# Hybrid layer: two self-attentions, gates, cross attention and squared-ReLU MLP

A Trainium2 kernel in raw Bass, and a series of changes to it. Each change is traced through the code, then its result is given.

The kernel runs one hybrid layer: projections, softmax attention with a distance bias (`mo_`), a second attention built from a softplus (`sb_`), gates, cross attention and a squared-ReLU MLP. Weight chunks after the first arrive by DMA in `raw`; the scalar engine writes the high part `w_hi`, the vector engine the low part `w_lo`, and the tensor engine adds three products per tile. The attention loop takes four head pairs: for each, the tensor engine makes two gate tiles in banks 0 and 1, finishes the `SB_Z` sums in banks 4 and 5, transposes `mo_u` into the two `MO_PT` banks, 6 and 0, and accumulates the attended values in bank 7. Each engine runs its own instruction stream, and every handover of a buffer or PSUM bank between engines rests on a semaphore count.

## The inputs

The reference program's inputs, by name, type and shape:

~~~text
x: float32 [1, 256, 1024]
mem: float32 [1, 256, 1024]
g_mix: float32 [1, 1024]
w_in: float32 [1, 1024, 5120]
w_br_moba: float32 [1, 512, 1024]
w_br_sb: float32 [1, 512, 1024]
w_out: float32 [1, 1024, 1024]
g_cross: float32 [1, 1024]
g_mem: float32 [1, 1024]
w_xq: float32 [1, 1024, 512]
w_xkv: float32 [1, 1024, 1024]
w_xo: float32 [1, 512, 1024]
g_mlp: float32 [1, 1024]
w_up: float32 [1, 1024, 4096]
w_down: float32 [1, 4096, 1024]
g_final: float32 [1024]
~~~

## The kernel

This version passes the check below. Parts that the changes do not touch are left out, as marked.

~~~python
import concourse.bass as bass
from concourse import mybir
from contextlib import ExitStack
P = 128
def weight_chunks(width, xw, d, ff):
    qkv, at = 3 * width, {}
    cols = [("w_in", 0, 8, base + 256 * j, 256) for base in (0, qkv) for j in range(4)]
    cols += [("w_in", 4 * j, 4, base, 512) for base in (2 * width, qkv + 2 * width) for j in range(2)]
    at["gate"] = len(cols)
    cols += [("w_in", 0, 8, 2 * qkv + 256 * j, 256) for j in range(2 * d // 256)]
    mem_k = [("w_xkv", 0, 8, 256 * j, 256) for j in range(2)]
    mem_v = [("w_xkv", 4 * j, 4, xw, 512) for j in range(2)]
    at["mem_k0"] = len(cols)
    cols += [mem_k[0]]
    at["branch"] = len(cols)
    cols += [(w, 0, 4, 512 * n, 512) for n in range(2) for w in ("w_br_moba", "w_br_sb")]
    at["out"] = len(cols)
    cols += [("w_out", 2 * j, 2, 0, 1024) for j in range(4)]
    at["mem_k1"], at["mem_v0"], at["xq"], at["mem_v1"] = (len(cols) + j for j in (0, 1, 2, 4))
    cols += [mem_k[1], mem_v[0]] + [("w_xq", 0, 8, 256 * j, 256) for j in range(2)] + [mem_v[1]]
    at["xo"] = len(cols)
    cols += [("w_xo", 2 * j, 2, 0, 1024) for j in range(2)]
# ... lines 23 to 31 left out
def hybrid_layer(nc, x, head0, head, chunk1, chunk2, mem, memT, g_final, weights, ff, out):
    fp32, f32r = mybir.dt.float32, mybir.dt.float32r
    ACT, ALU = mybir.ActivationFunctionType, mybir.AluOpType
    AX = mybir.AxisListType.X
    SEQ, D = x.shape[1], x.shape[2]
    TOK = SEQ // P
    KT = D // P
    HEADS, DH = 8, 64
    WIDTH = HEADS * DH
    XH, XDH = 4, 128
    XW = XH * XDH
    RING, RAW = 4, 6
    CH = 2048
    PAIRS = ff // (2 * P)
    EPS, NEG = 1e-6, -1e30
# ... lines 47 to 49 left out
    MK = [at_chunk["mem_k0"], at_chunk["mem_k1"]]
    MV = [at_chunk["mem_v0"], at_chunk["mem_v1"]]
    LAST = len(chunks) - 1
    BODY = 12
    PER = BODY // 2
    ITERS = (PAIRS - 4) // PER
# ... lines 56 to 58 left out
    def up_chunk(u):
        return UP0 + max(2 * u - 1, 0)
    def down_chunk(u):
        return min(UP0 + 2 * u + 2, LAST)
# ... lines 63 to 66 left out
    H = 512
    GAINS = 32
    PIECES = [(0, k, k + 1) for k in range(KT)] + [(1, k, k + 2) for k in range(0, 8, 2)] + [(2, 0, 4), (2, 4, 8)]
    def piece_no(i):
        return sum(k1 < KT for _, _, k1 in PIECES[:i + 1])
    ctx = ExitStack()
    with ctx:
# ... lines 74 to 83 left out
        def sb(name, shape, dt=fp32, over=None):
            return place(name, shape, dt, over)[0]
        def skip_to(place_in_512):
            at[0] += (place_in_512 - at[0]) % 512
        def by_tokens(name, step, place_in_512):
            skip_to(place_in_512)
            return place(name, [P, KT, SEQ + step // 4], f32r)
        def sem(name):
            return ctx.enter_context(nc.semaphore(name))
# ... lines 93 to 151 left out
        HEAD = KT * 2 * SEQ
        head_all = sb("head_all", [P, HEAD + GAINS], over=o - 4 * HEAD)
        gT = head_all[:, HEAD:HEAD + GAINS]
        def head_tile(k):
            return head_all[:, 2 * SEQ * (KT - 1 - k):2 * SEQ * (KT - k)]
        ident = sb("ident", [P, P])
        neg_ones_r = sb("neg_ones_r", [P, P], f32r)
        neg_ones = neg_ones_r[:, :].bitcast(fp32)
# ... lines 160 to 168 left out
        var = sb("var", [P, 5, 2])
        rstd = sb("rstd", [P, 5, 2])
        mo_max = sb("mo_max", [P, 4])
        mo_nmax = sb("mo_nmax", [P, 4])
        mo_sum = sb("mo_sum", [P, 4])
        mo_rsum = sb("mo_rsum", [P, 4])
        x3_ms = sb("x3_ms", [P, TOK, 2])
        x3_part = sb("x3_part", [P, TOK])
        x_scale = sb("x_scale", [P, 2])
        x_max = sb("x_max", [P, XH, 2])
        x_bias = sb("x_bias", [P, XH, 2])
        x_sum = sb("x_sum", [P, XH, 2])
        x_rsum = sb("x_rsum", [P, XH, 2])
        assert at[0] <= nc.sbuf_usable_end
        X, MEM, X1, X2, X3 = range(5)
        G_MIX, G_CROSS, G_MEM, G_MLP = range(0, 32, 8)
        banks = ctx.enter_context(nc.psum_tensor("bank", [P, 8, 512], fp32))
        bank = [banks[:, i, :] for i in range(8)]
        MO_S, MO_PT, SB_Z, ATT_O = (2, 3), (6, 0), (4, 5), 7
        WARM_UP = 8
        V_BANKS, MV_BANKS, X_S, X_PT = ((0, 1), (6, 7)), (5, 2), (0, 1, 3, 6), (7, 4, 3, 6)
        X_ROW_BANK, MEM_ROW_BANK = 7, 1
        P3, P4, P5, P2, P1, P6, P7 = 1, 2, 3, 5, 4, 6, 7
        X3_BANKS = (P4, P5, P2, P3)
        def UP_BANK(u):
            return 1 if u == 1 else 0
        x_in = [sem(f"x_in{t}") for t in range(TOK)]
        raw_in = [sem(f"raw_in{s}") for s in range(RAW)]
        head_arrived = [sem(f"head_arrived{k}") for k in range(KT - 1)] + [raw_in[0]]
        piece_in = [sem(f"piece_in{i}") for i in range(len(PIECES))]
        piece_hi, piece_lo = sem("piece_hi"), sem("piece_lo")
        diag_ready, row_done, row_ready = sem("diag_ready"), sem("row_done"), sem("row_ready")
        memT_in, mem_in, gfin_in = sem("memT_in"), sem("mem_in"), sem("gfin_in")
        stored = sem("stored")
        ident_ready, masks_ready, alibi_ready = sem("ident_ready"), sem("masks_ready"), sem("alibi_ready")
        zeros_ready = sem("zeros_ready")
        pool_step, dve_step = sem("pool_step"), sem("dve_step")
        w_hi_ready, w_lo_ready, w_used = sem("w_hi_ready"), sem("w_lo_ready"), sem("w_used")
        half_ready, sumsq_act, sumsq_dve = sem("half_ready"), sem("sumsq_act"), sem("sumsq_dve")
        rstd_ready = sem("rstd_ready")
        NAMES = {X: "x", MEM: "mem", X1: "x1", X2: "x2"}
        transposed = {n: sem(f"{NAMES[n]}_transposed") for n in (X1, X2)}
        hi_done = {n: sem(f"{s}_hi_done") for n, s in NAMES.items()}
        lo_done = {n: sem(f"{s}_lo_done") for n, s in NAMES.items()}
        qk_evac, v_evac, gate_evac = sem("qk_evac"), sem("v_evac"), sem("gate_evac")
        mo_s, mo_biased, mo_exp, mo_normed = sem("mo_s"), sem("mo_biased"), sem("mo_exp"), sem("mo_normed")
        mo_t, mo_pt = sem("mo_t"), sem("mo_pt")
        sb_z, sb_abs, sb_e, sb_ln = sem("sb_z"), sem("sb_abs"), sem("sb_e"), sem("sb_ln")
        sb_raw, sp_hi_done, sp_lo_done, sb_c = sem("sb_raw"), sem("sp_hi_done"), sem("sp_lo_done"), sem("sb_c")
        sb_exp, sb_av = sem("sb_exp"), sem("sb_av")
        att_hi, att_lo = sem("att_hi"), sem("att_lo")
        sig_ready = sem("sig_ready")
        mixed, mix_hi, mix_lo = sem("mixed"), sem("mix_hi"), sem("mix_lo")
# ... lines 222 to 235 left out
        def _(sp):
            def load(c, slot, used=None):
                if used is not None:
                    sp.wait_ge(w_used, used)
                sp.dma_start(raw[:, slot, :], weights[bass.ds(c, 1), :, :].rearrange("c p n -> (c p) n"))\
                    .then_inc(raw_in[slot], 16)
            def load_piece(i):
                c, k0, k1 = PIECES[i]
                cols = slice(k0 * 256, k1 * 256)
                src = (chunk1, chunk2)[c - 1][k0 // (k1 - k0)]
                sp.dma_start(raw[:, c, cols], src).then_inc(raw_in[c] if k1 == KT else piece_in[i], 16)
            sp.dma_start(head_all[:, HEAD - 2 * SEQ:HEAD + GAINS], head0).then_inc(head_arrived[0], 16)
            for k in range(1, KT):
# ... lines 249 to 266 left out
            sp.wait_ge(x_av, XH)
            sp.dma_start(gfin[:, :], g_final.rearrange("(a d) -> a d", a=1).to_broadcast([P, D])).then_inc(gfin_in, 16)
            for t in range(TOK):
                sp.wait_ge(fin, t + 1)
# ... lines 271 to 275 left out
        def _(pool):
            steps = [0]
            def step(ins):
                steps[0] += 1
                ins.then_inc(pool_step, 1)
                pool.wait_ge(pool_step, steps[0])
# ... lines 282 to 285 left out
            def rsqrt(n, t0=0, t1=TOK):
                step(nc.gpsimd.tensor_scalar(var[:, n, t0:t1], stat[:, n, t0:t1], 1.0 / D, EPS, ALU.mult, ALU.add))
                nc.gpsimd.tensor_tensor(rstd[:, n, t0:t1], var[:, n, t0:t1], half[:, t0:t1], ALU.pow)\
                    .then_inc(rstd_ready, 1)
# ... lines 290 to 296 left out
            step(nc.gpsimd.memset(future_r[:, :, :].bitcast(fp32), 0.0))
            step(nc.gpsimd.affine_select(out=future_r[:, :, :], in_=future_r[:, :, :].bitcast(fp32),
                                         compare_op=ALU.is_gt, fill=NEG, base=0, pattern=[[0, 2], [1, P]],
                                         channel_multiplier=-1))
            nc.gpsimd.tensor_copy(ident_r[:, :], ident[:, :]).then_inc(masks_ready, 1)
            step(nc.gpsimd.iota(alibi[:, 0, :], pattern=[[1, SEQ]], base=-P, channel_multiplier=-1,
                                allow_small_or_imprecise_dtypes=True))
            for h in range(HEADS - 1, -1, -1):
                step(nc.gpsimd.tensor_scalar(alibi[:, h, :], alibi[:, 0, :], 2.0 ** (-8.0 * (h + 1) / HEADS), 0.0,
                                             ALU.mult, ALU.add))
            for h in range(HEADS):
                last = nc.gpsimd.affine_select(out=alibi[:, h, :], in_=alibi[:, h, :], compare_op=ALU.is_ge, fill=NEG,
                                               base=P, pattern=[[-1, SEQ]], channel_multiplier=1)
# ... lines 310 to 312 left out
            pool.wait_ge(sumsq_dve, 3)
            rsqrt(X1)
            for t in range(TOK):
                pool.wait_ge(sumsq_act, 2 * t + 2)
                nc.gpsimd.tensor_scalar(x3_part[:, t:t + 1], x3_ms[:, t, 0:1], EPS, 0.0, ALU.add, ALU.add)\
                    .then_inc(x3_parted, 1)
                pool.wait_ge(x3_mean, t + 1)
                nc.gpsimd.tensor_tensor(rstd[:, X3, t:t + 1], var[:, X3, t:t + 1], half[:, 0:1], ALU.pow)\
                    .then_inc(rstd_ready, 1)
        T_AT = {X1: [(b, m) for b in (0, 1, 6, 7) for m in range(2)],
                X2: [(0, 0), (1, 0), (7, 0), (4, 0), (2, 0), (2, 1), (3, 0), (3, 1)]}
        def t_tile(n, k):
            b, m = T_AT[n][k]
            return bank[b][:, SEQ * m:SEQ * m + SEQ]
        def bank_full(n, k):
            return 1 + max(j for j in range(KT) if T_AT[n][j][0] == T_AT[n][k][0])
        def flat(t):
            return t.rearrange("p b t -> p (b t)")
        def sb_weights(p):
            return sb_aT1 if p == 1 else sb_aT
        @block.scalar
        def _(act):
            copy = nc.scalar.activation
            nc.scalar.preload_act_table_set("natural_log_exp_and_others")
            def split_hi(slot, rslot, arrived, used):
                act.wait_ge(raw_in[rslot], arrived)
                if used is not None:
                    act.wait_ge(w_used, used)
                copy(w_hi[:, slot, :], raw[:, rslot, :], ACT.Copy).then_inc(w_hi_ready, 1)
            def split(c):
                split_hi(c % RING, c % RAW, 16 * (c // RAW + 1), c - RING + 1 if c >= RING else None)
            def high_T(n, k, dst, g):
                act.wait_ge(transposed[n], bank_full(n, k))
                copy(dst[:, k, :], t_tile(n, k), ACT.Copy, scale=gT[:, g + k:g + k + 1]).then_inc(hi_done[n], 1)
            def high_in(n, k, dst, whole, g):
                copy(dst[:, k, :], whole[:, k, :], ACT.Copy, scale=gT[:, g + k:g + k + 1])\
                    .then_inc(hi_done[n], 1)
            def split_piece(i):
                c, k0, k1 = PIECES[i]
                cols = slice(k0 * 256, k1 * 256)
                act.wait_ge(raw_in[c] if k1 == KT else piece_in[i], 16)
                copy(w_hi[:, c, cols], raw[:, c, cols], ACT.Copy)\
                    .then_inc(w_hi_ready if k1 == KT else piece_hi, 1)
            for k in range(KT):
                act.wait_ge(head_arrived[k], 16)
                copy(hT_hi[:, k, :], head_tile(k)[:, 0:SEQ], ACT.Copy, scale=gT[:, G_MIX + k:G_MIX + k + 1])\
                    .then_inc(hi_done[X], 1)
                copy(w_hi[:, 0, k * SEQ:k * SEQ + SEQ], head_tile(k)[:, SEQ:2 * SEQ], ACT.Copy)\
                    .then_inc(w_hi_ready if k == KT - 1 else piece_hi, 1)
            for i in range(KT, len(PIECES)):
                split_piece(i)
# ... lines 364 to 369 left out
            def v_out(b):
                act.wait_ge(w_used, 10 + 2 * b)
                for t in range(TOK):
                    copy(v_tok[:, t, b * WIDTH:(b + 1) * WIDTH], bank[V_BANKS[b][t]][:, :], ACT.Copy,
                         scale=rstd[:, X, t:t + 1]).then_inc(v_evac, 1)
            def att_high(p):
                act.wait_ge(sb_av, p + 1)
                copy(aT_hi[:, p:p + 5:4, :], bank[ATT_O].rearrange("p (b q) -> p b q", b=2), ACT.Copy)\
                    .then_inc(att_hi, 1)
            def softplus_exp(p):
                act.wait_ge(sb_z, p + 1)
                if p:
                    act.wait_ge(sb_c, p)
                copy(sb_t[:, :, :], banks[:, SB_Z[0]:SB_Z[1] + 1, 0:384], ACT.Abs).then_inc(sb_abs, 1)
                act.wait_ge(sb_abs, p + 1)
                copy(sb_t[:, :, :], sb_t[:, :, :], ACT.Exp, scale=-1.0).then_inc(sb_e, 1)
# ... lines 386 to 407 left out
            for p in range(HEADS // 2):
# ... lines 409 to 411 left out
                if p >= 2:
                    act.wait_ge(sb_av, 2 * p - 3)
                copy(sb_weights(p)[:, :, :], banks[:, SB_Z[0]:SB_Z[1] + 1, 0:384], ACT.Exp).then_inc(sb_exp, 1)
                split(GATE0 + 2 * p + 4)
                if p:
# ... lines 417 to 420 left out
            att_high(HEADS // 2 - 1)
            act.wait_ge(gate_evac, 8)
            for n in range(2):
                for b in range(2):
# ... lines 425 to 466 left out
            def arrived(c, i):
                act.wait_ge(raw_in[c % RAW], 16 * (BODY // RAW) * i + 16 * (c // RAW + 1))
            def high_up(u, i=0):
                c = up_chunk(u)
                arrived(c, i)
                act.wait_ge(w_used, BODY * i + (c - RING + 1))
                copy(w_hi[:, c % RING, :], raw[:, c % RAW, :], ACT.Copy).then_inc(up_hi, 1)
# ... lines 474 to 483 left out
            def high_t24(u, i=0):
                act.wait_ge(t_made, 3 * PER * i + (3 * u + 3))
                copy(t_hi[:, u % 2, 2 * H:4 * H], t_sum[:, u % 2, 2 * H:4 * H], ACT.Copy).then_inc(t24_hi, 1)
            def square_relu(u, i=0):
# ... lines 488 to 492 left out
                copy(forms[:, 0:4 * P], relu[:, :], ACT.Square).then_inc(u_sq, 1)
            def high_forms(u, i=0, made=3, upto=8):
                act.wait_ge(s_made, 3 * PER * i + (3 * u + made))
                first = P if upto == 8 else 0
                copy(f_hi[:, u % 2, first:upto * P], forms[:, first:upto * P], ACT.Copy).then_inc(f_hi_done, 1)
            def mlp_step(u, i=0):
                if u > 1:
                    high_forms(u - 1, i)
                high_t13(u, i)
                high_down(u, i)
                square_relu(u, i)
                high_t24(u, i)
                high_up(u + 2, i)
# ... lines 506 to 546 left out
        def _(dve):
            steps = [0]
            def step(ins):
                steps[0] += 1
                ins.then_inc(dve_step, 1)
                dve.wait_ge(dve_step, steps[0])
            sub = ALU.subtract
            def low(dst, whole, high):
                return nc.vector.tensor_tensor(dst, whole, high.bitcast(fp32), sub)
            def split_lo(slot, rslot, hi):
                dve.wait_ge(w_hi_ready, hi)
                low(w_lo[:, rslot, :], raw[:, rslot, :], w_hi[:, slot, :]).then_inc(w_lo_ready, 1)
            def split(c):
                split_lo(c % RING, c % RAW, c + 1)
            def low_T(n, k, hi, lo, g):
                dve.wait_ge(hi_done[n], bank_full(n, k))
                nc.vector.scalar_tensor_tensor(lo[:, k, :], t_tile(n, k), gT[:, g + k:g + k + 1],
                                               hi[:, k, :].bitcast(fp32), ALU.mult, sub).then_inc(lo_done[n], 1)
            def sum_squares(scratch, src, n, t):
                return nc.vector.tensor_tensor_reduce(out=scratch, in0=src, in1=src, scale=1.0, scalar=0.0,
                                                      op0=ALU.mult, op1=ALU.add, accum_out=stat[:, n, t:t + 1])
            def low_in(n, k, hi, lo, whole, g):
                dve.wait_ge(hi_done[n], k + 1)
                nc.vector.scalar_tensor_tensor(lo[:, k, :], whole[:, k, :], gT[:, g + k:g + k + 1],
                                               hi[:, k, :].bitcast(fp32), ALU.mult, sub).then_inc(lo_done[n], 1)
            def split_piece(i):
                c, k0, k1 = PIECES[i]
                cols = slice(k0 * 256, k1 * 256)
                dve.wait_ge(*((w_hi_ready, c + 1) if k1 == KT else (piece_hi, piece_no(i))))
                low(w_lo[:, c, cols], raw[:, c, cols], w_hi[:, c, cols])\
                    .then_inc(w_lo_ready if k1 == KT else piece_lo, 1)
            def diagonal(n, rows):
                dve.wait_ge(rstd_ready, rows)
# ... lines 580 to 583 left out
            def spread(dst, b, rows):
                dve.wait_ge(row_done, rows)
                nc.vector.tensor_copy(dst[:, :], bank[b][:, 0:SEQ]).then_inc(row_ready, 1)
            def halves_of(t):
                return t.rearrange("p (a n) -> p a n", a=2)
            def twice(row):
                return row.rearrange("p (a n) -> p a n", a=1).to_broadcast([P, 2, SEQ])
            nc.vector.memset(zeros[:, :], 0.0).then_inc(zeros_ready, 1)
            for k in range(KT):
                dve.wait_ge(head_arrived[k], 16)
                dve.wait_ge(hi_done[X], k + 1)
                nc.vector.scalar_tensor_tensor(hT_lo[:, k, :], head_tile(k)[:, 0:SEQ],
                                               gT[:, G_MIX + k:G_MIX + k + 1], hT_hi[:, k, :].bitcast(fp32),
                                               ALU.mult, sub).then_inc(lo_done[X], 1)
                dve.wait_ge(*((w_hi_ready, 1) if k == KT - 1 else (piece_hi, k + 1)))
                low(w_lo[:, 0, k * SEQ:k * SEQ + SEQ], head_tile(k)[:, SEQ:2 * SEQ], w_hi[:, 0, k * SEQ:k * SEQ + SEQ])\
                    .then_inc(w_lo_ready if k == KT - 1 else piece_lo, 1)
            for i in range(KT, len(PIECES)):
                split_piece(i)
# ... lines 603 to 608 left out
            spread(rstd_row, X_ROW_BANK, 1)
            dve.wait_ge(row_ready, 1)
            for c in range(8):
                dve.wait_ge(w_used, c + 1)
# ... lines 613 to 620 left out
            def att_low(p):
                dve.wait_ge(att_hi, p + 1)
                low(aT_lo[:, p:p + 5:4, :], bank[ATT_O].rearrange("p (b q) -> p b q", b=2), aT_hi[:, p:p + 5:4, :])\
                    .then_inc(att_lo, 1)
            def scores(p):
                dve.wait_ge(mo_s, p + 1)
                if p:
                    dve.wait_ge(mo_t, p)
                for i in range(2):
                    for q, (a, b, c) in enumerate(((0, 128, 128), (128, 384, 0))):
                        last = nc.vector.tensor_tensor_reduce(out=mo_u[:, i, a:b], in0=bank[MO_S[i]][:, a:b],
                                                              in1=alibi[:, 2 * p + i, c:SEQ], scale=1.0, scalar=-3e38,
                                                              op0=ALU.add, op1=ALU.max,
                                                              accum_out=mo_max[:, 2 * i + q:2 * i + q + 1])
                step(last)
                nc.vector.tensor_scalar(mo_nmax[:, :], mo_max[:, :], -1.0, None, ALU.mult).then_inc(mo_biased, 1)
                dve.wait_ge(sb_ln, p + 1)
                nc.vector.scalar_tensor_tensor(sb_sp[:, :, :], banks[:, SB_Z[0]:SB_Z[1] + 1, 0:384], 0.0, sb_t[:, :, :],
                                               ALU.max, ALU.add).then_inc(sb_raw, 1)
                dve.wait_ge(mo_exp, p + 1)
                step(nc.vector.reciprocal(mo_rsum[:, :], mo_sum[:, :]))
                for i in range(2):
                    for q, (a, b) in enumerate(((0, 128), (128, 384))):
                        last = nc.vector.tensor_scalar(mo_u[:, i, a:b], mo_u[:, i, a:b],
                                                       mo_rsum[:, 2 * i + q:2 * i + q + 1], None, ALU.mult)
                last.then_inc(mo_normed, 1)
                dve.wait_ge(sp_hi_done, p + 1)
                low(sp_lo[:, :, :], sb_sp[:, :, :], sp_hi[:, :, :]).then_inc(sp_lo_done, 1)
            dve.wait_ge(alibi_ready, HEADS)
            scores(0)
            diagonal(MEM, 2)
# ... lines 652 to 656 left out
            split(15)
            spread(mem_row, MEM_ROW_BANK, 2)
            def gate_out(h):
                dve.wait_ge(w_used, GATE0 + h + 1)
                nc.vector.tensor_tensor(gateT[:, 2 * h:2 * h + 2, :], halves_of(bank[h % 2][:, :]),
                                        twice(rstd_row[:, :]), ALU.mult).then_inc(gate_evac, 1)
            dve.wait_ge(lo_done[MEM], KT)
            for p in range(HEADS // 2):
                if p == HEADS // 2 - 1:
                    dve.wait_ge(sb_av, 2)
                gate_out(2 * p)
                split(GATE0 + 2 * p + 4)
                if p:
                    att_low(p - 1)
                dve.wait_ge(mo_t, p + 1)
                if p:
                    dve.wait_ge(sb_av, p)
                for i in range(2):
                    last = nc.vector.tensor_copy(mo_pT[:, i, :], bank[MO_PT[i]][:, 0:384])
                last.then_inc(mo_pt, 1)
                if p + 1 < HEADS // 2:
                    scores(p + 1)
                gate_out(2 * p + 1)
                split(GATE0 + 2 * p + 5)
            att_low(HEADS // 2 - 1)
            split(24)
            def mem_k_out(i, b):
                dve.wait_ge(row_ready, 2)
                dve.wait_ge(w_used, MK[i] + 1)
                nc.vector.tensor_tensor(mkT[:, 2 * i:2 * i + 2, :], halves_of(bank[b][:, :]), twice(mem_row[:, :]),
                                        ALU.mult).then_inc(mk_evac, 1)
            mem_k_out(0, 3)
            for j in range(4):
                n, jj = j // 2, j % 2
                dve.wait_ge(w_used, BR0 + 2 * n + 1)
                dve.wait_ge(sig_ready, 2 * n + 1)
                if j >= 2:
# ... lines 694 to 697 left out
                dve.wait_ge(sig_ready, 2 * n + 2)
                step(nc.vector.tensor_tensor(gated_b[:, jj, :], bank[4 * n + 2 + jj][:, :],
                                             flat(gateT[:, 8 + 2 * j:10 + 2 * j, :]), ALU.mult))
                nc.vector.tensor_tensor(gated_a[:, jj, :], gated_a[:, jj, :], gated_b[:, jj, :], ALU.add)\
# ... lines 702 to 710 left out
            def wait_tile(t, c, n, used):
                i = 2 * t + c
                dve.wait_ge(*((tile_done, 3 * n + i + 1) if i < 3 else (w_used, used)))
            def add_residual(n, used, banks, done):
                for t in range(TOK):
                    for c in range(2):
# ... lines 717 to 757 left out
            def low_up(u, i=0):
                c = up_chunk(u)
                dve.wait_ge(up_hi, PER * i + (u + 1))
                low(w_lo[:, c % RAW, :], raw[:, c % RAW, :], w_hi[:, c % RING, :]).then_inc(up_lo, 1)
            def low_down(u, a, b, made, i=0):
                c = down_chunk(u)
                dve.wait_ge(down_hi, PER * i + (u + 1))
                dve.wait_ge(t_made, 3 * PER * i + made)
                cols = slice(H * a, H * b)
                low(w_lo[:, c % RAW, cols], raw[:, c % RAW, cols], w_hi[:, c % RING, cols]).then_inc(down_lo, 1)
            def blocks(t, n):
                return t.rearrange("p (b n) -> p b n", n=n)
# ... lines 770 to 783 left out
            def sum_t2(u, i=0):
                sum_t(u, T2, B22, T1, 3 * u + 1, i)
            def sum_t4(u, i=0):
                sum_t(u, T4, B21, T2, 3 * u + 2, i)
            def low_t13(u, i=0):
                dve.wait_ge(t13_hi, PER * i + (u + 1))
                dve.wait_ge(t_made, 3 * PER * i + (3 * u + 2))
                low(t_lo[:, u % 2, 0:2 * H], t_sum[:, u % 2, 0:2 * H], t_hi[:, u % 2, 0:2 * H]).then_inc(t_lo_done, 1)
            def low_t24(u, i=0):
                dve.wait_ge(t24_hi, PER * i + (u + 1))
                dve.wait_ge(t_made, 3 * PER * i + (3 * u + 3))
                low(t_lo[:, u % 2, 2 * H:4 * H], t_sum[:, u % 2, 2 * H:4 * H], t_hi[:, u % 2, 2 * H:4 * H])\
                    .then_inc(t_lo_done, 1)
            def form(n, of):
                return forms[:, n * P:n * P + of * P]
            def form_s31(u, i=0):
                dve.wait_ge(u_sq, PER * i + (u + 1))
                a21 = form(A21, 1).rearrange("p (a n) -> p a n", a=1).to_broadcast([P, 2, P])
                nc.vector.tensor_tensor(blocks(form(S3, 2), P), a21, blocks(form(A11, 2), P), sub).then_inc(s_made, 1)
            def form_s2(u, i=0):
                dve.wait_ge(s_made, 3 * PER * i + (3 * u + 1))
                nc.vector.tensor_tensor(form(S2, 1), form(A11, 1), form(S1, 1), sub).then_inc(s_made, 1)
            def form_s4(u, i=0):
                dve.wait_ge(s_made, 3 * PER * i + (3 * u + 2))
                nc.vector.tensor_tensor(form(S4, 1), form(A12, 1), form(S2, 1), sub).then_inc(s_made, 1)
            def low_forms(u, i=0, upto=8):
                dve.wait_ge(f_hi_done, PER * i + (u + 1))
                cols = slice(P if upto == 8 else 0, upto * P)
                low(f_lo[:, u % 2, cols], forms[:, cols], f_hi[:, u % 2, cols]).then_inc(f_lo_done, 1)
            def mlp_step(u, i=0):
                sum_t13(u, i)
                if u > 1:
                    low_forms(u - 1, i)
                sum_t2(u, i)
                low_up(u + 1, i)
                sum_t4(u, i)
                low_down(u, B11, B22 + 1, 3 * u + 2, i)
                low_t13(u, i)
                form_s31(u, i)
                low_down(u, B21, B21 + 1, 3 * u + 3, i)
                form_s2(u, i)
                low_t24(u, i)
                form_s4(u, i)
            low_up(0)
            low_up(1)
            add_residual(1, XO0 + 2, (2, 3, 5, 6), x2_ready)
            for k in range(KT):
                low_T(X2, k, hT_hi, hT_lo, G_MLP)
            sum_t13(0)
            sum_t2(0)
            sum_t4(0)
            low_down(0, B11, B22 + 1, 2)
            low_t13(0)
            form_s31(0)
            form_s2(0)
            form_s4(0)
            low_down(0, B21, B21 + 1, 3)
            low_t24(0)
            low_forms(0)
            mlp_step(1)
            with dve.Fori(0, ITERS) as i:
                for u in range(2, 2 + PER):
                    mlp_step(u, i)
            dve.wait_ge(x2_sumsq, TOK)
            step(nc.vector.tensor_scalar(var[:, X2, :], stat[:, X2, :], 1.0 / D, EPS, ALU.mult, ALU.add))
            step(nc.vector.reciprocal(rstd[:, X2, :], var[:, X2, :]))
            step(nc.vector.tensor_scalar(neg_rstd[:, :], rstd[:, X2, :], -1.0, None, ALU.mult))
            u = PAIRS - 2
            mlp_step(u)
            low_down(u + 1, 0, 2, 3 * u + 3)
            low_forms(u)
            u = PAIRS - 1
            low_down(u, 2, 4, 3 * u)
            dve.wait_ge(gfin_in, 16)
            dve.wait_ge(u_sq, u + 1)
            a = blocks(forms[:, :], P)
            nc.vector.tensor_tensor(a[:, D1:D2 + 1, :], a[:, A11:A12 + 1:2, :], a[:, A21:A22 + 1:2, :], sub)                .then_inc(s_made, 1)
            def add_p(t, c, src, scale):
                s = res[:, t, 512 * c:512 * c + 512]
                return nc.vector.scalar_tensor_tensor(s, src, scale[:, t:t + 1], s, ALU.mult, ALU.add)
            r2, n2 = rstd[:, X2, :], neg_rstd[:, :]
            dve.wait_ge(p1_out, 1)
            dve.wait_ge(p_done, 3)
            nc.vector.tensor_tensor(v_form[:, :], p1_copy[:, :], bank[P6][:, :], sub).then_inc(v_made, 1)
            add_p(1, 0, p1_copy[:, :], r2)
            low_forms(u, upto=6)
            dve.wait_ge(v_made, 1)
            nc.vector.tensor_tensor(w_form[:, :], v_form[:, :], bank[P7][:, :], sub).then_inc(v_made, 1)
            add_p(1, 1, v_form[:, :], n2).then_inc(v_made, 1)
            dve.wait_ge(v_made, 2)
            add_p(0, 0, w_form[:, :], r2)
            add_p(0, 1, w_form[:, :], n2).then_inc(v_made, 1)
            dve.wait_ge(v_made, 4)
            def x3(t, c):
                wait_tile(t, c, 2, LAST + 1)
                add_p(t, c, bank[X3_BANKS[2 * t + c]][:, :], r2).then_inc(x3_ready, 1)
            def gain(t, c):
                s = slice(512 * c, 512 * c + 512)
                dve.wait_ge(x3_ready, TOK * t + c + 1)
                nc.vector.tensor_tensor(xs[:, t, s], res[:, t, s], gfin[:, s], ALU.mult).then_inc(gained, 1)
            def normed(t, cols):
                dve.wait_ge(gained, 2 * t + 2)
                dve.wait_ge(rstd_ready, 4 + t)
                nc.vector.tensor_scalar(xs[:, t, cols], xs[:, t, cols], rstd[:, X3, t:t + 1], None, ALU.mult)\
                    .then_inc(fin, 1)
            x3(0, 0)
            gain(0, 0)
            x3(0, 1)
            add_p(1, 1, bank[P5][:, :], r2).then_inc(v_made, 1)
            x3(1, 0)
            gain(0, 1)
            dve.wait_ge(v_made, 5)
            x3(1, 1)
            normed(0, slice(0, D))
# ... lines 898 to 901 left out
        def _(pe):
            mm, tr = nc.tensor.matmul, nc.tensor.transpose
            def weights_T(c, xh, xl, k0, nk, outs, used, kt_wait=None, between=None):
                cols = CH // nk
                if used is not None:
                    pe.wait_ge(w_lo_ready, used)
                order = [(k, m) for m in range(len(outs)) for k in range(nk)]
                if kt_wait:
                    order = [(k, m) for k in range(nk) for m in range(len(outs))]
                for k, m in order:
                    if kt_wait and m == 0:
                        kt_wait(k)
                    if between and (k, m) == (0, 1):
                        between()
                    at_ = k * cols + m * P
                    wh, wl = w_hi[:, c % RING, at_:at_ + P], w_lo[:, c % RAW, at_:at_ + P]
                    first = k == 0 and (m == 0 or not kt_wait)
                    for n, (w, v) in enumerate(((wh, xh), (wh, xl), (wl, xh))):
                        last = mm(outs[m], w, v[:, k0 + k, :], start=first and n == 0, stop=k == nk - 1 and n == 2,
                                  skip_group_check=bool(kt_wait))
                last.then_inc(w_used, 1)
            def weights_move(chunk, xh, xl, k0, nk, outs, used, start, stop, tiles=False, between=None):
                cols = CH // nk
                wh, wl = w_hi[:, chunk % RING, :], w_lo[:, chunk % RAW, :]
                pe.wait_ge(w_lo_ready, used)
                for t in range(TOK):
                    for cs in ([[0], [1]] if tiles else [range(cols // 512)]):
# ... lines 929 to 939 left out
            def halves(b):
                return [bank[b][:, 0:SEQ], bank[b][:, SEQ:2 * SEQ]]
# ... lines 942 to 951 left out
            def pieces_of(c):
                def wait(k):
                    if c == 0:
                        pe.wait_ge(lo_done[X], k + 1)
                    for i, (chunk, k0, k1) in enumerate(PIECES):
                        if (chunk, k0) == (c, k):
                            pe.wait_ge(*((w_lo_ready, c + 1) if k1 == KT else (piece_lo, piece_no(i))))
                return wait
            def spread_rstd(b, n):
                pe.wait_ge(masks_ready, 1)
                pe.wait_ge(diag_ready, n)
                mm(bank[b][:, 0:SEQ], neg_ones, rstd_diag[:, :], start=True, stop=True).then_inc(row_done, 1)
            for c in range(8):
                if c == X_ROW_BANK:
                    pe.wait_ge(row_ready, 1)
                weights_T(c, hT_hi, hT_lo, 0, KT, halves(c), c + 1 if c > 2 else None,
                          pieces_of(c) if c <= 2 else None,
                          (lambda: spread_rstd(X_ROW_BANK, 1)) if c == 3 else None)
            def scores(p):
                if p:
                    pe.wait_ge(mo_normed, p)
                    pe.wait_ge(sb_exp, p)
                heads = [(i, slice(DH * i, DH * i + DH)) for i in range(2)]
                for i, r in heads:
                    q, k = qkT[r, p, :], qkT[r, 4 + p, :]
                    mm(bank[MO_S[i]][:, 0:128], q[:, 0:P], k[:, 0:P], start=True, stop=True)
                for i, r in heads:
                    q, k = qkT[r, p, :], qkT[r, 4 + p, :]
                    last = mm(bank[MO_S[i]][:, 128:384], q[:, P:SEQ], k, start=True, stop=True)
                last.then_inc(mo_s, 1)
                for i, r in heads:
                    q, k = qkT[r, 8 + p, :], qkT[r, 12 + p, :]
                    mm(bank[SB_Z[i]][:, 0:256], k[:, 0:P], q, start=True, stop=False, skip_group_check=True)
                for i, r in heads:
                    q, k = qkT[r, 8 + p, :], qkT[r, 12 + p, :]
                    mm(bank[SB_Z[i]][:, 256:384], k[:, P:SEQ], q[:, P:SEQ], start=False, stop=False,
                       skip_group_check=True)
                if p == 0:
                    pe.wait_ge(masks_ready, 2)
                for i in range(2):
                    last = mm(bank[SB_Z[i]][:, 0:384].rearrange("p (b q) -> p b q", b=3)[:, 0:3:2, :], ident_r[:, :],
                              future_r[:, :, :], start=False, stop=False, skip_group_check=True)
                last.then_inc(sb_z, 1)
            for c in range(8, 12):
# ... lines 996 to 1000 left out
                if c == 9:
                    pe.wait_ge(qk_evac, 8)
                    scores(0)
            def gate(h, m):
                c = GATE0 + h
                for kk in range(KT):
                    a = kk * 256 + m * P
                    wh, wl = w_hi[:, c % RING, a:a + P], w_lo[:, c % RAW, a:a + P]
                    for n, (w, v) in enumerate(((wh, hT_hi), (wh, hT_lo), (wl, hT_hi))):
                        last = mm(halves(h % 2)[m], w, v[:, kk, :], start=kk == 0 and n == 0,
                                  stop=kk == KT - 1 and n == 2)
                return last
            def attended(p):
                o = bank[ATT_O]
                for b, a_ in enumerate((mo_pT, sb_weights(p))):
                    if b == 1:
                        pe.wait_ge(sb_exp, p + 1)
                    for kt, (qa, qb, ka, kb) in enumerate(((0, 256, 0, 256), (128, 256, 256, 384))):
                        for i in range(2):
                            v0 = b * WIDTH + DH * (2 * p + i)
                            last = mm(o[DH * i:DH * i + DH, SEQ * b + qa:SEQ * b + qb], v_tok[:, kt, v0:v0 + DH],
                                      a_[:, i, ka:kb], start=b == 0 and kt == 0, stop=kt == 1, skip_group_check=True)
                last.then_inc(sb_av, 1)
            def attend(p):
                pe.wait_ge(mo_pt, p + 1)
                if p:
                    pe.wait_ge(att_lo, p)
                attended(p)
            for p in range(HEADS // 2):
                if p:
                    pe.wait_ge(mo_pt, p)
                if p == 0:
                    pe.wait_ge(v_evac, 2)
                    spread_rstd(MEM_ROW_BANK, 2)
                else:
                    pe.wait_ge(gate_evac, 2 * p - 1)
                pe.wait_ge(w_lo_ready, GATE0 + 2 * p + 1)
                gate(2 * p, 0)
                gate(2 * p, 1).then_inc(w_used, 1)
                pe.wait_ge(sp_lo_done, p + 1)
                for i in range(2):
                    z = bank[SB_Z[i]]
                    for sp in (sp_hi, sp_lo):
                        mm(z[:, 128:256], neg_ones_r[:, :], sp[:, i, 256:384], start=False, stop=False,
                           skip_group_check=True)
                    mm(z[:, 0:384], neg_tri_r[:, :], sp_hi[:, i, :], start=False, stop=False, skip_group_check=True)
                    last = mm(z[:, 0:384], neg_tri_r[:, :], sp_lo[:, i, :], start=False, stop=True,
                              skip_group_check=True)
                last.then_inc(sb_c, 1)
                pe.wait_ge(*((gate_evac, 2 * p) if p else (row_ready, 2)))
                pe.wait_ge(w_lo_ready, GATE0 + 2 * p + 2)
                gate(2 * p + 1, 0)
                pe.wait_ge(mo_normed, p + 1)
                pe.wait_ge(gate_evac, 2 * p + 1)
                if p == 0:
                    pe.wait_ge(v_evac, 4)
                for i in range(2):
                    for j in range(3):
                        t = tr(bank[MO_PT[i]][:, P * j:P * j + P], mo_u[:, i, P * j:P * j + P], ident[:, :])
                t.then_inc(mo_t, 1)
                if p:
                    attend(p - 1)
                if p + 1 < HEADS // 2:
                    scores(p + 1)
                gate(2 * p + 1, 1).then_inc(w_used, 1)
            attend(HEADS // 2 - 1)
            pe.wait_ge(lo_done[MEM], KT)
            weights_T(MK[0], mT_hi, mT_lo, 0, KT, halves(3), MK[0] + 1)
            pe.wait_ge(gate_evac, 8)
            pe.wait_ge(att_lo, 4)
            for n in range(2):
                for b in range(2):
                    c = BR0 + 2 * n + b
                    o = 4 * n + 2 * b
                    if c == BR0 + 1:
                        pe.wait_ge(mk_evac, 1)
                    if c == BR0 + 2:
                        pe.wait_ge(sb_exp, HEADS // 2)
                    weights_T(c, aT_hi, aT_lo, 4 * b, 4, halves(o) + halves(o + 1), c + 1)
            for j in range(4):
                c = OUT0 + j
                pe.wait_ge(mix_lo, j + 1)
                if j == 0:
                    pe.wait_ge(mixed, 2)
# ... lines 1085 to 1148 left out
            def down_plain(u):
# ... lines 1150 to 1153 left out
                for p, pairs in ((P4, ((A21, B11), (A22, B21))), (P5, ((A21, B12), (A22, B22))),
                                 (P2, ((A11, B11), (A12, B21))), (P3, ((D1, B12), (D2, B22)))):
                    for k, (a, n) in enumerate(pairs):
                        sh, sl = f_hi[:, b, a * P:a * P + P], f_lo[:, b, a * P:a * P + P]
                        for j, (s, w) in enumerate(((sh, wh), (sh, wl), (sl, wh))):
                            last = mm(bank[p], s, w[:, n * H:n * H + H], start=False, stop=(k, j) == (1, 2),
                                      skip_group_check=True)
                    last.then_inc(w_used if p == P3 else tile_done, 1)
            up(0, kt_wait=lambda k: pe.wait_ge(lo_done[X2], k + 1))
            up(1)
# ... lines 1164 to 1172 left out
def kernel(**inputs):
# ... lines 1174 to 1176 left out
    def transposed(a):
        return a[0].T.reshape(-1, P, a.shape[1]).transpose(1, 0, 2)
# ... lines 1179 to 1193 left out
    for name, a in laid_out.items():
        a = np.ascontiguousarray(a)
        arrays[f"in_{name}_dram"] = a
        args.append(nc.dram_tensor(f"in_{name}_dram", a.shape, mybir.dt.from_np(a.dtype), kind="ExternalInput").ap())
    shape = inputs["x"].shape
    out = nc.dram_tensor("out_dram", shape, mybir.dt.float32, kind="ExternalOutput").ap()
# ... lines 1200 to 1202 left out
~~~

## The check

Each version is built for the chip and then run in the instruction-level simulator with its race detector on. The run must end, and the outputs must be finite and agree with the reference within bounds. A version can fail by a data race (a PSUM bank conflict among them), a semaphore race, a deadlock, NaN or inf, wrong values, a read of memory that it has not written, or a refusal by the build. The simulator fills memory that was never written with NaN and refuses most reads of bytes that still belong to an earlier tile.

## Change 1, to the kernel above

~~~diff
--- before.py
+++ after.py
@@ -184,7 +184,7 @@
         G_MIX, G_CROSS, G_MEM, G_MLP = range(0, 32, 8)
         banks = ctx.enter_context(nc.psum_tensor("bank", [P, 8, 512], fp32))
         bank = [banks[:, i, :] for i in range(8)]
-        MO_S, MO_PT, SB_Z, ATT_O = (2, 3), (6, 0), (4, 5), 7
+        MO_S, MO_PT, SB_Z, ATT_O = (2, 3), 6, (4, 5), 7
         WARM_UP = 8
         V_BANKS, MV_BANKS, X_S, X_PT = ((0, 1), (6, 7)), (5, 2), (0, 1, 3, 6), (7, 4, 3, 6)
         X_ROW_BANK, MEM_ROW_BANK = 7, 1
@@ -328,6 +328,11 @@
             return 1 + max(j for j in range(KT) if T_AT[n][j][0] == T_AT[n][k][0])
         def flat(t):
             return t.rearrange("p b t -> p (b t)")
+        def mo_pt_block(i, j):
+            return bank[MO_PT][:, P * j:P * j + P] if i == 0 else banks[:, MO_PT - 2 + j, 384:512]
+        def mo_pt_head(i):
+            return bank[MO_PT][:, 0:384].rearrange("p (j n) -> p j n", j=3) if i == 0 \
+                else banks[:, MO_PT - 2:MO_PT + 1, 384:512]
         def sb_weights(p):
             return sb_aT1 if p == 1 else sb_aT
         @block.scalar
@@ -672,7 +677,7 @@
                 if p:
                     dve.wait_ge(sb_av, p)
                 for i in range(2):
-                    last = nc.vector.tensor_copy(mo_pT[:, i, :], bank[MO_PT[i]][:, 0:384])
+                    last = nc.vector.tensor_copy(mo_pT[:, i, :].rearrange("p (j n) -> p j n", j=3), mo_pt_head(i))
                 last.then_inc(mo_pt, 1)
                 if p + 1 < HEADS // 2:
                     scores(p + 1)
@@ -1027,8 +1032,6 @@
                     pe.wait_ge(att_lo, p)
                 attended(p)
             for p in range(HEADS // 2):
-                if p:
-                    pe.wait_ge(mo_pt, p)
                 if p == 0:
                     pe.wait_ge(v_evac, 2)
                     spread_rstd(MEM_ROW_BANK, 2)
@@ -1050,16 +1053,15 @@
                 pe.wait_ge(*((gate_evac, 2 * p) if p else (row_ready, 2)))
                 pe.wait_ge(w_lo_ready, GATE0 + 2 * p + 2)
                 gate(2 * p + 1, 0)
+                if p:
+                    attend(p - 1)
                 pe.wait_ge(mo_normed, p + 1)
-                pe.wait_ge(gate_evac, 2 * p + 1)
                 if p == 0:
                     pe.wait_ge(v_evac, 4)
                 for i in range(2):
                     for j in range(3):
-                        t = tr(bank[MO_PT[i]][:, P * j:P * j + P], mo_u[:, i, P * j:P * j + P], ident[:, :])
+                        t = tr(mo_pt_block(i, j), mo_u[:, i, P * j:P * j + P], ident[:, :])
                 t.then_inc(mo_t, 1)
-                if p:
-                    attend(p - 1)
                 if p + 1 < HEADS // 2:
                     scores(p + 1)
                 gate(2 * p + 1, 1).then_inc(w_used, 1)
~~~

The change packs both heads' transposed weights into bank 6 and columns 384:512 of banks 4, 5 and 6, moves `attend(p - 1)` ahead of the transposes, and drops two waits. Two things are to be checked: whether the blocks in banks 4 and 5 coexist with `SB_Z` reads and the groups `scores(p + 1)` starts, and whether every transpose follows the previous `mo_pT` copy.

For pair `p` the tensor engine finishes banks 4 and 5 (`SB_Z`) at `last.then_inc(sb_c, 1)`. Only then does the scalar engine read columns 0:384 of both with the `ACT.Exp` copy that raises `sb_exp` to `p + 1`. `mo_pt_block(1, 0)` now writes bank 4, columns 384:512. At `p = 0` the waits between are `row_ready`, `w_lo_ready`, `mo_normed` at 1 and `v_evac` at 4. `mo_normed` is raised before `sp_lo_done`, hence before `sb_c`; `v_evac` counts copies out of `V_BANKS`. No wait counts the `Exp`, and the Trainium skill's page "PSUM — Partial Sum Buffer" says disjoint columns of one bank still collide.

The start in `scores(p + 1)` clears bits, not data. Yet it writes banks 4 and 5 after waiting for `mo_normed` and `sb_exp`, without `mo_pt`, so it can meet the `mo_pT` copy. This second fault stands behind the transposes in the tensor engine's order.

`attend(p - 1)` waits for `mo_pt` at `p` ahead of the transposes, so the second place holds. The write to bank 4 still races with the `Exp`.

Verdict: it fails with a data race.

Result: the version failed with a data race.

~~~text
PsumBankConflict: PSUM bank conflict (core 0): PE WRITE(bank) and the earlier Activation READ(bank) both use PSUM bank 4, partitions 0-31, and nothing orders them: the earlier instruction is Activation instruction #57 and engine PE is only synchronized with Activation instructions through #56. Two engines may not access one 2048-byte PSUM bank within the same 32-partition quadrant at the same time, reads included and whether or not their bytes overlap (here partitions 0-127 on Activation and 0-127 on PE): the bank is one single-ported RAM per partition and the hardware does not arbitrate. On trn2 the NEFF runs to completion and NRT reports TRAINIUM_NC_ERROR_TYPE_PSUM_COLLISION (NRT_EXEC_COMPLETED_WITH_ERR, code 1004), a colliding read can return corrupted data and a colliding Activation or DVE write is mostly dropped; measured for every pairing of a PE write, an Activation read or write and a DVE read or write in one block, clean across quadrants and across banks. Order the two with a semaphore wait, or put them on different banks. (neuron-cc's scheduler fences such pairs, in a pass concourse does not run; Tile serializes the accesses to each PSUM bank.)
[cut]
~~~

## Change 2, to the kernel above

~~~diff
--- before.py
+++ after.py
@@ -1047,23 +1047,23 @@
                     last = mm(z[:, 0:384], neg_tri_r[:, :], sp_lo[:, i, :], start=False, stop=True,
                               skip_group_check=True)
                 last.then_inc(sb_c, 1)
-                pe.wait_ge(*((gate_evac, 2 * p) if p else (row_ready, 2)))
-                pe.wait_ge(w_lo_ready, GATE0 + 2 * p + 2)
-                gate(2 * p + 1, 0)
                 pe.wait_ge(mo_normed, p + 1)
-                pe.wait_ge(gate_evac, 2 * p + 1)
                 if p == 0:
                     pe.wait_ge(v_evac, 4)
                 for i in range(2):
                     for j in range(3):
                         t = tr(bank[MO_PT[i]][:, P * j:P * j + P], mo_u[:, i, P * j:P * j + P], ident[:, :])
                 t.then_inc(mo_t, 1)
-                if p:
-                    attend(p - 1)
+                pe.wait_ge(*((gate_evac, 2 * p) if p else (row_ready, 2)))
+                pe.wait_ge(w_lo_ready, GATE0 + 2 * p + 2)
+                gate(2 * p + 1, 0)
                 if p + 1 < HEADS // 2:
                     scores(p + 1)
                 gate(2 * p + 1, 1).then_inc(w_used, 1)
-            attend(HEADS // 2 - 1)
+                pe.wait_ge(mo_pt, p + 1)
+                if p:
+                    pe.wait_ge(att_lo, p)
+                attended(p)
             pe.wait_ge(lo_done[MEM], KT)
             weights_T(MK[0], mT_hi, mT_lo, 0, KT, halves(3), MK[0] + 1)
             pe.wait_ge(gate_evac, 8)
~~~

The change puts the transposes of pair `p` before `gate(2 * p + 1, 0)`, drops the wait on `gate_evac` at `2 * p + 1`, and runs `attended(p)` at the end of its own iteration. Two things are to be checked: whether `mo_pt` and `att_lo` reach their counts without work queued behind `attended(p)`, and whether `gate_out(2 * p)` has read bank 0 before the transposes write it.

At the end of iteration `p` the tensor engine waits for `mo_pt` at `p + 1` and `att_lo` at `p`. The vector engine's copy behind `mo_pt` needs `gate_out(2 * p)`, `mo_t` at `p + 1` and `sb_av` at `p`; `att_low(p - 1)` needs `att_hi` at `p`, which also follows `sb_av` at `p`. The gate and the transposes stand earlier in the same iteration, and `sb_av` reached `p` through `attended(p - 1)` one iteration before. `attended(p)` then needs `sb_exp` at `p + 1`, behind `sb_c` at `p + 1`. Nothing queued behind it is needed.

`gate(2 * p, 0)` and `gate(2 * p, 1)` fill bank 0, which `gate_out(2 * p)` reads. The transposes with `i = 1` write columns 0:384 of the same bank, since `MO_PT[1]` is 0. At `p = 0` the waits between gate and transposes are `sp_lo_done` at 1, `mo_normed` at 1 and `v_evac` at 4. The first two are raised in `scores(0)`, which the vector engine runs before its pair loop and so before `gate_out(0)`; the third belongs to the scalar engine. The transposes can therefore overwrite the gate tile before or during its read.

Verdict: it fails with a data race.

Result: the version failed with a data race.

~~~text
PsumBankConflict: PSUM bank conflict (core 0): DVE READ(bank) and the earlier PE WRITE(bank) both use PSUM bank 0, partitions 0-31, and nothing orders them: the earlier instruction is PE instruction #562 and engine DVE is only synchronized with PE instructions through #548. Two engines may not access one 2048-byte PSUM bank within the same 32-partition quadrant at the same time, reads included and whether or not their bytes overlap (here partitions 0-127 on PE and 0-127 on DVE): the bank is one single-ported RAM per partition and the hardware does not arbitrate. On trn2 the NEFF runs to completion and NRT reports TRAINIUM_NC_ERROR_TYPE_PSUM_COLLISION (NRT_EXEC_COMPLETED_WITH_ERR, code 1004), a colliding read can return corrupted data and a colliding Activation or DVE write is mostly dropped; measured for every pairing of a PE write, an Activation read or write and a DVE read or write in one block, clean across quadrants and across banks. Order the two with a semaphore wait, or put them on different banks. (neuron-cc's scheduler fences such pairs, in a pass concourse does not run; Tile serializes the accesses to each PSUM bank.)
[cut]
~~~

## Change 3, to the kernel above

~~~diff
--- before.py
+++ after.py
@@ -1027,8 +1027,6 @@
                     pe.wait_ge(att_lo, p)
                 attended(p)
             for p in range(HEADS // 2):
-                if p:
-                    pe.wait_ge(mo_pt, p)
                 if p == 0:
                     pe.wait_ge(v_evac, 2)
                     spread_rstd(MEM_ROW_BANK, 2)
@@ -1050,6 +1048,8 @@
                 pe.wait_ge(*((gate_evac, 2 * p) if p else (row_ready, 2)))
                 pe.wait_ge(w_lo_ready, GATE0 + 2 * p + 2)
                 gate(2 * p + 1, 0)
+                if p:
+                    attend(p - 1)
                 pe.wait_ge(mo_normed, p + 1)
                 pe.wait_ge(gate_evac, 2 * p + 1)
                 if p == 0:
@@ -1058,8 +1058,6 @@
                     for j in range(3):
                         t = tr(bank[MO_PT[i]][:, P * j:P * j + P], mo_u[:, i, P * j:P * j + P], ident[:, :])
                 t.then_inc(mo_t, 1)
-                if p:
-                    attend(p - 1)
                 if p + 1 < HEADS // 2:
                     scores(p + 1)
                 gate(2 * p + 1, 1).then_inc(w_used, 1)
~~~

The change drops the wait on `mo_pt` at the top of each tensor-engine iteration after the first and moves `attend(p - 1)`, which waits on `mo_pt` itself, ahead of the transposes. Two things are to be checked: whether the `mo_pT` copy of pair `p - 1` has read bank 0 before `gate(2 * p, 0)` writes it, and whether `attend(p - 1)` waits for nothing that needs `mo_t` of pair `p`.

`MO_PT[1]` is bank 0, and `gate(2 * p, 0)` writes bank 0 too. In its iteration `p - 1` the vector engine runs `gate_out(2 * p - 2)`, which raises `gate_evac` to `2 * p - 1`, then the two `mo_pT` copies, the second reading bank 0 and raising `mo_pt` to `p`, and only after them `gate_out(2 * p - 1)`. At `p = 1` the tensor engine now enters `gate(2, 0)` after `gate_evac` at 1 and `w_lo_ready` at `GATE0 + 1 + 2` = 15. Both are raised ahead of the copies: the first by `gate_out(0)`, the second before the loop, where `split(15)` already brings the count to 16. The `scores(1)` in between waits for `mo_normed` and `sb_exp` at 1, neither of which follows the copy. `attend(0)` with its `mo_pt` wait now stands behind both bank 0 gates.

`attend(p - 1)` waits for `mo_pt` at `p`, `att_lo` at `p - 1` and `sb_exp` at `p`. They need `mo_t` at `p`, `sb_av` at `p - 1` and `sb_c` at `p`, all issued earlier, so no circle forms.

The gate's first matmul can overwrite bank 0 while the copy of pair 0 reads it.

Verdict: it fails with a data race.

Result: the version failed with a data race.

~~~text
PsumBankConflict: PSUM bank conflict (core 0): PE WRITE(bank) and the earlier DVE READ(bank) both use PSUM bank 0, partitions 0-31, and nothing orders them: the earlier instruction is DVE instruction #84 and engine PE is only synchronized with DVE instructions through #81. Two engines may not access one 2048-byte PSUM bank within the same 32-partition quadrant at the same time, reads included and whether or not their bytes overlap (here partitions 0-127 on DVE and 0-127 on PE): the bank is one single-ported RAM per partition and the hardware does not arbitrate. On trn2 the NEFF runs to completion and NRT reports TRAINIUM_NC_ERROR_TYPE_PSUM_COLLISION (NRT_EXEC_COMPLETED_WITH_ERR, code 1004), a colliding read can return corrupted data and a colliding Activation or DVE write is mostly dropped; measured for every pairing of a PE write, an Activation read or write and a DVE read or write in one block, clean across quadrants and across banks. Order the two with a semaphore wait, or put them on different banks. (neuron-cc's scheduler fences such pairs, in a pass concourse does not run; Tile serializes the accesses to each PSUM bank.)
[cut]
~~~
